# A change to a kernel

A Trainium2 kernel in raw Bass. Each change is traced through the code before it is run; then its result is given, and at the end why.

## The inputs

From the reference program:

~~~python
D_MODEL = 1024
BATCH = 1
SEQ = 256
DEPTH = 2
D_FF = 2816
NORM_EPS = 1e-6
N_BRANCH = 3
RW_HEADS = 8
RW_HEAD_DIM = 64
RW_WIDTH = RW_HEADS * RW_HEAD_DIM
RW_DECAY_RANK = 64
RW_ICL_RANK = 64
RW_VRES_RANK = 32
RW_GATE_RANK = 128
RW_GN_EPS = 64e-5
CV_CHANNELS = 512
CONV_TAPS = 31
CV_LN_EPS = 1e-5
MLA_HEADS = 8
MLA_Q_RANK = 384
MLA_KV_RANK = 256
MLA_NOPE = 64
MLA_ROPE = 32
MLA_QK = MLA_NOPE + MLA_ROPE
MLA_V = 64
ROPE_THETA = 10000.0
Q_BLOCK = 128
RW_COLS = 3 * RW_WIDTH + 2 * RW_DECAY_RANK + 2 * RW_ICL_RANK + RW_GATE_RANK
CV_COLS = 2 * CV_CHANNELS
MLA_COLS = MLA_Q_RANK + MLA_KV_RANK + MLA_ROPE
GATE_COLS = N_BRANCH * D_MODEL
N_IN = RW_COLS + CV_COLS + MLA_COLS + GATE_COLS
kernel_name = 'hybrid_rwkv7_conformer_mla_encoder'
~~~

The reference program's inputs, by name, type and shape:

~~~text
x: float32 [1, 256, 1024]
positions: int32 [1, 256]
norm_ffn1: float32 [2, 1024]
ffn1_w1: float32 [2, 1024, 2816]
ffn1_w3: float32 [2, 1024, 2816]
ffn1_w2: float32 [2, 2816, 1024]
norm_mix: float32 [2, 1024]
w_in: float32 [2, 1024, 6688]
rw_mu: float32 [2, 1920]
rw_w0: float32 [2, 2, 512]
rw_w_up: float32 [2, 2, 64, 512]
rw_a0: float32 [2, 2, 512]
rw_a_up: float32 [2, 2, 64, 512]
rw_g_up: float32 [2, 128, 512]
rw_k_k: float32 [2, 512]
rw_k_a: float32 [2, 512]
rw_r_k: float32 [2, 8, 64]
rw_v0: float32 [1, 512]
rw_v_down: float32 [1, 1024, 32]
rw_v_up: float32 [1, 32, 512]
rw_gn_g: float32 [2, 512]
rw_gn_b: float32 [2, 512]
rw_w_branch: float32 [2, 512, 1024]
cv_dw_w: float32 [2, 31, 512]
cv_dw_b: float32 [2, 512]
cv_ln_g: float32 [2, 512]
cv_ln_b: float32 [2, 512]
cv_w_branch: float32 [2, 512, 1024]
mla_q_norm: float32 [2, 384]
mla_w_uq: float32 [2, 384, 768]
mla_kv_norm: float32 [2, 256]
mla_w_ukv: float32 [2, 256, 1024]
mla_qk_q_g: float32 [2, 96]
mla_qk_k_g: float32 [2, 96]
mla_w_branch: float32 [2, 512, 1024]
w_o: float32 [2, 1024, 1024]
norm_ffn2: float32 [2, 1024]
ffn2_w1: float32 [2, 1024, 2816]
ffn2_w3: float32 [2, 1024, 2816]
ffn2_w2: float32 [2, 2816, 1024]
~~~

## The kernel

This version passes the check below. Parts that the changes do not touch are left out, as marked.

~~~python
import numpy as np
from contextlib import ExitStack
import concourse.bass as bass
import concourse.mybir as mybir
F = mybir.dt.float32
R = mybir.dt.float32r
BF = mybir.dt.bfloat16
ALU = mybir.AluOpType
ACT = mybir.ActivationFunctionType
AX = mybir.AxisListType
P = 128
D = 1024
S = 256
DEPTH = 2
FF = 2816
KC = D // P
NFF = FF // P
NT = S // P
# ... lines 19 to 22 left out
RW = H * HD
RC = RW // P
# ... lines 25 to 33 left out
LEVELS = 6
# ... lines 35 to 45 left out
RAW, HL = 3, 3
# ... lines 47 to 53 left out
BRANCH_ORDER = (2, 1, 0)
# ... lines 55 to 82 left out
def constants():
# ... lines 84 to 115 left out
    lev = np.zeros((P, 2, LEVELS - 1, C))
    for n in range(LEVELS):
# ... lines 118 to 125 left out
    sc = np.ones((P, 2, S))
# ... lines 127 to 135 left out
PIECES = KC
PAIRS = RC
FILL_A = {"latent squares": 12, "latents normed": 24, "squares": 20, "inverse": 10, "turned": 12, "scored": 20}
for _p in range(PAIRS):
# ... lines 140 to 151 stand in the diff
        self.pieces, self.done = 0, 0
    def at(self, point, lag=0):
        assert self.points.pop(0) == point, point
        self.pieces += self.plan[point]
        while self.done < self.pieces // self.unit - lag:
            next(self.work)
            self.done += 1
# ... lines 159 to 163 left out
class Steps:
# ... lines 165 to 167 left out
    def mark(self, key):
        self.n += 1
        assert key not in self.now, key
        self.now[key] = self.n
        return self.sem, 1
    def at(self, key):
        if self.known is None:
            return self.sem, 1
        total, values = self.known[self.name]
        return self.sem, self.layer * total + values[key]
    def counted(self):
        return self.n, self.now
def program(nc, x, pos, stream, vecs, cst_in, msk_in, lora, wuq_in, wukv_in, out, known):
    ctx = ExitStack()
    with ctx:
# ... lines 183 to 199 left out
        gs = sb("gs", [P, 2, S])
# ... lines 201 to 213 left out
        banks = ctx.enter_context(nc.psum_tensor("banks", [P, 8, 512], F))
        bank = [banks[:, i, :] for i in range(8)]
# ... lines 216 to 230 left out
        merged = view(4 * Q1, KC, S)
# ... lines 232 to 269 left out
        kr = view(M0 + 4 * Q1, RC, NT, 2, P)
# ... lines 271 to 273 left out
        tk = view(M0 + 8 * Q1, 3, NT, RW)
# ... lines 275 to 289 left out
        def cc(name, n, at=0, rows=P):
# ... lines 291 to 308 left out
        tile_used = sem("tile_used")
# ... lines 310 to 319 left out
        vec = Steps(sem("vector_step"), "vec", known)
        act = Steps(sem("scalar_step"), "act", known)
        ten = Steps(sem("tensor_step"), "ten", known)
        poo = Steps(sem("pool_step"), "poo", known)
# ... lines 324 to 349 left out
                sp.wait_ge(vec.sem, 1 if known is None else (DEPTH - 1) * known["vec"][0] +
                           known["vec"][1][("residual", 1, m)])
# ... lines 352 to 354 left out
        def _(pool):
# ... lines 356 to 358 left out
            def first_norm(base):
                for c in range(1, KC - 1):
# ... lines 361 to 364 left out
                    nc.gpsimd.tensor_tensor(fsq[:, 0, :], fsq[:, 0, :], fsq[:, c, :], ALU.add).then_inc(first_sums, 1)
            def norm(i):
                for c in range(1, KC - 1):
                    pool.wait_ge(*act.at(("squares", i, c)))
                    if c > 1:
                        pool.wait_ge(*poo.at(("sums", i, c - 1)))
                    settled(pool)
                    nc.gpsimd.tensor_tensor(fsq[:, 0, :], fsq[:, 0, :], fsq[:, c, :], ALU.add)\
                        .then_inc(*poo.mark(("sums", i, c)))
# ... lines 374 to 376 left out
            pool.wait_ge(*vec.at(("g lo", 0, 2)))
# ... lines 378 to 385 left out
            for c in range(KC):
                nc.gpsimd.tensor_tensor(fsq[:, c, :], xT[:, c, :], rstd[:, 1, :], ALU.mult)\
                    .then_inc(*poo.mark(("x normed", c)))
            pool.wait_ge(*vec.at(("h lo", KC - 1)))
            settled(pool)
            nc.gpsimd.memset(upad[:, :, 0:HALF], 0.0).then_inc(*poo.mark("pad left"))
            nc.gpsimd.memset(upad[:, :, HALF + S:], 0.0).then_inc(*poo.mark("pad right"))
            pool.wait_ge(*act.at("cv mean"))
            settled(pool)
            for c in range(RC):
                nc.gpsimd.tensor_tensor(cvo[:, c, :], cvo[:, c, :], cv_st[:, 0, :], ALU.subtract)\
                    .then_inc(*poo.mark(("cv centred", c)))
            pool.wait_ge(*vec.at("cv inverse"))
            pool.wait_ge(*act.at("cv squares"))
            pool.wait_ge(*poo.at(("cv centred", RC - 1)))
            settled(pool)
            for c in range(RC):
                nc.gpsimd.tensor_tensor(cvo[:, c, :], cvo[:, c, :], cv_st[:, 1, :], ALU.mult)\
                    .then_inc(*poo.mark(("cv normed", c)))
            for c in range(RC):
                pool.wait_ge(*act.at(("cv weighted", c)))
                settled(pool)
                nc.gpsimd.tensor_tensor(cvo[:, c, :], cvo[:, c, :], cv_sq[:, c, :], ALU.mult)\
                    .then_inc(*poo.mark(("cv act", c)))
            for c in range(RC):
                pool.wait_ge(*act.at(("u hi", 1, c)))
                pool.wait_ge(*poo.at(("cv act", c)))
                settled(pool)
                nc.gpsimd.tensor_tensor(c_lo[:, c, :], cvo[:, c, :], c_hi[:, c, :].bitcast(F), ALU.subtract)\
                    .then_inc(*poo.mark(("u", 1, c)))
            norm(2)
            pool.wait_ge(*vec.at(("hx lo", 2, KC - 1)))
# ... lines 418 to 426 left out
        def _(pe):
# ... lines 428 to 454 left out
            def norm(i):
# ... lines 456 to 459 left out
                else:
                    pe.wait_ge(*act.at(("squares", i, KC - 1)))
                    pe.wait_ge(*poo.at(("sums", i, KC - 2)))
# ... lines 463 to 465 left out
            def ffn(f, tile0):
# ... lines 467 to 478 left out
                for b in range(KC * NFF):
# ... lines 480 to 483 left out
                    if m == 0:
                        pe.wait_ge(*vec.at(("g lo", f, j)))
# ... lines 486 to 496 left out
            first_tiles(lambda k: vec.at(("hx lo", 1, k)), hx_hi, hx_lo,
# ... lines 498 to 502 left out
            def tile_pieces(n, o):
                pe.wait_ge(lo_ready, L * TILES + n + 1 + RAW)
                for k in range(KC):
                    if n == T_CV:
                        pe.wait_ge(*vec.at(("h lo", k)))
# ... lines 508 to 511 left out
                    yield
            def fill_a():
                for n in range(T_CV, T_BR):
                    if n < T_RW:
# ... lines 516 to 518 left out
                        yield from tile_pieces(n, bank[6 + c % 2][:, e * S:(e + 1) * S])
                    else:
                        i = n - T_RW
                        if i < 2:
                            pe.wait_ge(*vec.at(("glu", RC - 2 + i)))
                        else:
                            pe.wait_ge(*act.at(("column", n - 2)))
# ... lines 526 to 534 stand in the diff
                        if late:
                            pe.wait_ge(*vec.at(("merge", BRANCH_ORDER[back // KC], back % KC)))
                            yield from tile_pieces(gates + e, bank[bank0 + (c + e) % nb][:, S:2 * S])
                    pe.wait_ge(lo_ready, L * TILES + y + 1 + RAW)
                    for e in range(2):
                        back = KC * order + c + e - nb
                        if back >= 0 and not late:
# ... lines 542 to 548 stand in the diff
                            if e == 1 and k == RC - 1:
                                last.then_inc(tile_used, 1)
                            yield
                    if not late:
                        for e in range(2):
                            yield from tile_pieces(gates + e, bank[bank0 + (c + e) % nb][:, S:2 * S])
            def fill_r():
                pe.wait_ge(*act.at(("column", T_VD - 1)))
# ... lines 557 to 563 stand in the diff
            fa.at("latent squares")
            pe.wait_ge(*act.at("latent squares"))
            for a, b, o in ((0, QC, 0), (QC, QC + KVC, S)):
                for c in range(a, b):
                    m = TE.matmul(bank[0][:, o:o + S], cc("ones", P), sq_lat[:, c, :], start=c == a, stop=c == b - 1)
            m.then_inc(*ten.mark("latent norms"))
            fa.at("latents normed")
# ... lines 571 to 592 left out
            m.then_inc(*ten.mark("k turned"))
# ... lines 594 to 610 left out
            m.then_inc(*ten.mark("sums"))
# ... lines 612 to 634 left out
            m.then_inc(*ten.mark("q turned"))
# ... lines 636 to 710 left out
            for d in range(2):
                if d == 0:
# ... lines 713 to 716 left out
                    m.then_inc(*ten.mark("key sums"))
# ... lines 718 to 737 left out
                    pe.wait_ge(*vec.at("values"))
# ... lines 739 to 744 left out
                pe.wait_ge(*vec.at(("kr kk", d)))
# ... lines 746 to 753 left out
                for i in range(3):
                    if i:
                        pe.wait_ge(*vec.at(("bt" if i == 1 else "kt", d)))
                    for t in range(NT):
# ... lines 758 to 761 left out
                        m.then_inc(*ten.mark(("tk", d, q)))
                fr.at(("tk", d))
                pe.wait_ge(*act.at(("tk", d, 5)))
                pe.wait_ge(*vec.at(("kr", d)))
                for q in QUADS:
# ... lines 767 to 769 left out
                    order = [(*m, t, e) for t in range(NT) for i in range(2) for m in members(q)[i::2]
                             for e in range(2)]
                    for x, h, r, j, t, e in order:
# ... lines 773 to 775 left out
                    for x, h, r, j, t, e in order:
# ... lines 777 to 779 left out
                    m.then_inc(*ten.mark(("pairs", d, q)))
                    for x, h, r, j, t, e in order:
# ... lines 782 to 786 left out
                    m.then_inc(*ten.mark(("turned pairs", d, q)))
                    fr.at(("pairs", d, q))
                both = [(x, t, i, slice(HD * i, HD * i + HD), slice(HD - HD * i, P - HD * i))
                        for x in range(4) for t in range(NT) for i in range(2)]
                for lv in range(1, LEVELS):
                    for q in QUADS:
                        pe.wait_ge(*vec.at(("g2", d, 1) if lv == 1 and q == 0 else ("mn", d, q, lv - 1)))
                        settled(pe)
                        for x, t, i, e, f in both:
# ... lines 796 to 801 stand in the diff
                        for x, t, i, e, f in both:
                            o = slice((x * NT + t) * C, (x * NT + t + 1) * C)
                            if lv < LEVELS - 1:
                                TE.matmul(bank[3 * q + 1 + i][e, o], mn[f, i, 4 * q + x, t, :], zz[f, 4 * q + x, t, :],
# ... lines 806 to 808 left out
                        m.then_inc(*ten.mark(("mz", d, q, lv)))
# ... lines 810 to 816 left out
                for q in QUADS:
                    pe.wait_ge(*vec.at(("mn", d, q, LEVELS - 1)))
                    settled(pe)
                    for x, h, _, _ in members(q):
                        for t in range(NT):
                            for i, (e, f) in enumerate(halves):
                                m = TE.matmul(bank[3 * q + 1][e, (x % 4 * NT + t) * C:(x % 4 * NT + t + 1) * C],
                                              mn[f, i, x, t, :], tk[f, 0, t, h * HD:(h + 1) * HD],
# ... lines 825 to 867 left out
                if d == 0:
                    pe.wait_ge(*act.at(("sw", 1)))
                    lora(1, 1, (2, 5))
                    pe.wait_ge(*vec.at(("conv", *CONV_TAPS[-1][::-1])))
# ... lines 872 to 907 left out
            m.then_inc(*ten.mark("gn mean"))
# ... lines 909 to 916 left out
            pe.wait_ge(*act.at("gn squares"))
            for j in range(RC):
                m = TE.matmul(bank[0][0:H, 0:S], cc("es", H, j * SUMS), tB[:, j, :], start=j == 0, stop=j == RC - 1)
            m.then_inc(*ten.mark("gn sums"))
            fr.at("gn sums")
            pe.wait_ge(*vec.at("gn inverse"))
# ... lines 923 to 926 left out
            m.then_inc(*ten.mark("gn spread"))
            for _ in branch_pieces(2, 0, 4, 4, u_hi, u_lo):
                pass
            pe.wait_ge(*vec.at(("merge", 0, KC - 3)))
            first_tiles(lambda k: vec.at(("m lo", k)), m_hi, m_lo,
                        [(L * TILES + T_WO + e, (T_WO + e) % HL, bank[4 + e][:, 0:S], True) for e in range(2)])
            for c in range(2, KC):
                pe.wait_ge(*vec.at(("x mixed", c - 4) if c >= 4 else ("merge", 0, KC - 4 + c)))
# ... lines 935 to 943 left out
        def _(sc):
            SE = nc.scalar
            def hi(L, m):
                sc.wait_ge(raw_in[m % RAW], (L * (TILES // RAW) + (m // RAW + 1)) * 16)
                sc.wait_ge(tile_used, L * TILES + (m + 1))
                SE.copy(whi[:, m % HL, :], raw[:, m % RAW, :]).then_inc(hi_ready, 1)
# ... lines 950 to 959 left out
            def used(n):
                sc.wait_ge(tile_used, L * TILES + n + 1 + HL)
            def chunk(i, c):
# ... lines 963 to 968 left out
                sc.wait_ge(*vec.at(("residual", 0, c) if i == 1 else ("x mixed", c)))
                SE.mul(hx_hi[:, c, :], xT[:, c, :], vv("norm_mix" if i == 1 else "norm_ffn2", c))\
                    .then_inc(*act.mark(("hx hi", i, c)))
# ... lines 972 to 978 left out
            def ffn(f, tile0):
                def sig(j):
                    sc.wait_ge(*vec.at(("ab", f, j)))
                    SE.activation(g_s[:, j % 2, :], ab[:, j % 3, 0, :], ACT.Sigmoid).then_inc(*act.mark(("sig", f, j)))
                def g_round(j):
                    sc.wait_ge(*vec.at(("glu", f, j)))
                    SE.copy(gg[:, j, 0, :], g_f[:, j % 2, :]).then_inc(*act.mark(("g hi", f, j)))
# ... lines 986 to 997 left out
                for n in range(NFF):
# ... lines 999 to 1001 left out
                    if f == 0 and n == ROPE_AT + 11:
# ... lines 1003 to 1006 left out
                        SE.preload_act_table(ACT.Sigmoid)
            def h_round(c):
                sc.wait_ge(*poo.at(("x normed", c)))
                SE.mul(h_hi[:, c, :], fsq[:, c, :], vv("norm_mix", c)).then_inc(*act.mark(("h hi", c)))
            ffn(0, T_FFN1)
            hi(L, T_MLA + HL)
            root(1)
            hi(L, T_MLA + 1 + HL)
            hi(L, T_MLA + 2 + HL)
            for a, b in ((0, 2), (2, 5), (5, KC)):
                for c in range(a, b):
                    h_round(c)
                hi(L, T_MLA + (3 if a == 0 else 4 if a == 2 else 5) + HL)
            def fill_a():
                for n in range(T_CV, T_BR):
                    src = bank[6 + (n - T_RW) % 2]
                    used(n)
                    if n < T_RW:
                        if (n - T_CV) % 2:
# ... lines 1026 to 1028 left out
                            SE.activation(gs[:, c % 2, :], bank[6 + c % 2][:, S:2 * S], ACT.Sigmoid)\
                                .then_inc(*act.mark(("column", n)))
                    elif n < T_VD:
                        i = n - T_RW
                        sc.wait_ge(*(vec.at(("mixed", i - 4) if i >= 4 else "pp edges")))
                        SE.copy(pp[:, i % 4, 1:S + 1], src[:, 0:S])
                        SE.mul(pt[:, i % 4, :], src[:, 0:S], mus[:, 0, i:i + 1]).then_inc(*act.mark(("column", n)))
                    else:
                        sc.wait_ge(*vec.at(("mixed", N_RW - 1)))
                        SE.copy(wag[0:32, 3, :], src[0:32, 0:S]).then_inc(*act.mark(("column", n)))
                    hi(L, n + HL)
                    yield
            def branch_tiles(order, b, bank0, nb):
# ... lines 1042 to 1047 stand in the diff
                    yield
                    for e in range(2):
                        back = KC * order + c + e - 2
                        if back >= 0:
                            sc.wait_ge(*vec.at(("merge", BRANCH_ORDER[back // KC], back % KC)))
                        else:
                            sc.wait_ge(*vec.at(("glu", RC + back)))
                        used(n + 2 if order == 2 else n + 1 + e)
                        SE.activation(gs[:, e, :], bank[bank0 + (c + e) % nb][:, S:2 * S], ACT.Sigmoid)\
                            .then_inc(*act.mark(("gate", b, c + e)))
                        if order < 2 or e == 1:
                            hi(L, n + 1 + e + HL)
                        if order == 2 and c + e >= 2:
                            m_round(c + e - 2)
                        yield
            def m_round(c):
                sc.wait_ge(*vec.at(("merge", 0, c)))
                SE.copy(m_hi[:, c, :], merged[:, c, :]).then_inc(*act.mark(("m hi", c)))
            def fill_r():
                yield from branch_tiles(0, 2, 6, 2)
                yield from branch_tiles(1, 1, 6, 2)
            fa = Filling(FILL_A, fill_a(), PIECES)
            fr = Filling(FILL_R, fill_r(), PIECES)
# ... lines 1071 to 1074 left out
            fa.at("latent squares")
# ... lines 1076 to 1079 left out
            fa.at("latents normed")
            pairs = lambda b: bank[b].rearrange("p (j t) -> p j t", j=2)
            for g in range(2):
                sc.wait_ge(*ten.at(("k", g)))
                SE.copy(kn[:, 2 * g:2 * g + 2, :], pairs(2 + g)).then_inc(*act.mark(("k", g)))
# ... lines 1085 to 1087 left out
            SE.copy(qr, pairs(0)).then_inc(*act.mark("q rotary"))
            sc.wait_ge(*act.at("q rotary"))
            SE.activation(qr_sq, qr, ACT.Square)
            for g in range(2):
                sc.wait_ge(*ten.at(("q", g)))
                SE.copy(qn[:, 2 * g:2 * g + 2, :], pairs(4 + g)).then_inc(*act.mark(("q", g)))
# ... lines 1094 to 1099 left out
            fa.at("squares")
            sc.wait_ge(*ten.at("sums"))
# ... lines 1102 to 1104 left out
            fa.at("inverse")
            fa.at("turned")
# ... lines 1107 to 1113 left out
                    SE.activation(prob[p % 2][:, e, t, :], bank[e][:, t * S:(t + 1) * S], ACT.Exp,
                                  bias=mx[:, p % 2, i:i + 1], scale=SCALE, accum_out=mx[:, p % 2, 4 + i:5 + i])\
                        .then_inc(*act.mark(("exp", p, i)))
            def u_round(j):
# ... lines 1118 to 1142 stand in the diff
            SE.preload_act_table(ACT.Sqrt)
            sc.wait_ge(*ten.at("key sums"))
            SE.activation(rn_rw[0:H, 0, :], bank[4][0:H, 0:S], ACT.Sqrt).then_inc(*act.mark("key rms"))
            SE.preload_act_table(ACT.Sigmoid)
            fr.at("key sums")
            def sw(d, two_banks):
                sc.wait_ge(*ten.at(("lora", d, 0)))
                for c in range(RC):
                    m = SE.activation(tA[:, c, :], bank[two_banks[c // 2]][:, (c % 2) * S:(c % 2 + 1) * S], ACT.Sigmoid,
                                      bias=vv("w0", d * RC + c))
                m.then_inc(*act.mark(("sw", d)))
            def icl(d, two_banks):
                sc.wait_ge(*ten.at(("lora", d, 1)))
                for c in range(RC):
                    m = SE.activation(tB[:, c, :], bank[two_banks[c // 2]][:, (c % 2) * S:(c % 2 + 1) * S], ACT.Sigmoid,
# ... lines 1158 to 1171 left out
            for d in range(2):
                if d == 0:
# ... lines 1174 to 1177 left out
                    for c in range(RC):
                        m = SE.activation(nu[:, c, :], bank[4 + c // 2][:, (c % 2) * S:(c % 2 + 1) * S], ACT.Sigmoid,
                                          bias=vv("v0", c))
                    m.then_inc(*act.mark("nu"))
                    SE.activation(wag[:, 2, :], wag[:, 2, :], ACT.Sigmoid).then_inc(*act.mark("wag gate"))
                    fr.at("nu")
                if d == 0:
                    exps_of(0)
                    ends(0)
                    SE.preload_act_table(ACT.Sigmoid)
                if d == 0:
                    fr.at("values")
# ... lines 1190 to 1193 left out
                fr.at(("kr", d))
                for q in range(6):
                    sc.wait_ge(*ten.at(("tk", d, q)))
                    SE.copy(tk[:, q // NT, q % NT, :], bank[q][:, :]).then_inc(*act.mark(("tk", d, q)))
                fr.at(("tk", d))
                if d:
                    for c in range(RC):
                        sc.wait_ge(*poo.at(("cv normed", c)))
                        SE.activation(cv_sq[:, c, :], cvo[:, c, :], ACT.Sigmoid, bias=vv("ln_b", c), scale=vv("ln_g", c))\
# ... lines 1203 to 1207 left out
                                              scale=vv("ln_g", i)).then_inc(*act.mark(("cv weighted", i)))
                if d:
                    for c in range(RC):
                        sc.wait_ge(*poo.at(("cv act", c)))
# ... lines 1212 to 1217 stand in the diff
                    SE.copy(slots(gv, q), bank[3 * q]).then_inc(*act.mark(("gv", d, q)))
                for q in QUADS:
                    sc.wait_ge(*ten.at(("x", d, q)))
                    SE.copy(slots(xs, q), bank[3 * q + 1]).then_inc(*act.mark(("x", d, q)))
# ... lines 1222 to 1235 left out
                if d == 0:
                    sc.wait_ge(*poo.at(("cv centred", RC - 1)))
                    SE.activation(cv_sq, cvo, ACT.Square).then_inc(*act.mark("cv squares"))
                fr.at(("state", d, 2))
                if d == 0:
# ... lines 1241 to 1245 left out
                    SE.preload_act_table(ACT.Sigmoid)
            fr.at("sums over")
            sc.wait_ge(*vec.at("gn centred"))
            SE.activation(tB, osum, ACT.Square).then_inc(*act.mark("gn squares"))
            SE.preload_act_table(ACT.Sqrt)
            sc.wait_ge(*ten.at("gn sums"))
            SE.activation(rn_rw[0:H, 1, :], bank[0][0:H, 0:S], ACT.Sqrt, bias=cc("eps", 1, 1, H), scale=1.0 / HD)\
                .then_inc(*act.mark("gn rms"))
# ... lines 1254 to 1256 left out
            for c in range(RC):
                sc.wait_ge(*vec.at(("rw out", c)))
                SE.copy(u_hi[:, c, :], osum[:, c, :]).then_inc(*act.mark(("u hi", 0, c)))
# ... lines 1260 to 1271 left out
        def _(ve):
            V = nc.vector
            TT, TS, STT = V.tensor_tensor, V.tensor_scalar, V.scalar_tensor_tensor
            def lo(L, m):
                ve.wait_ge(hi_ready, L * TILES + (m + 1))
                TT(wlo[:, m % HL, :], raw[:, m % RAW, :], whi[:, m % HL, :].bitcast(F), ALU.subtract)\
                    .then_inc(lo_ready, 1)
            for i in range(RAW):
                V.memset(gs[:, 0, i:i + 1], 0.0).then_inc(lo_ready, 1)
# ... lines 1281 to 1293 left out
            def used(n):
                ve.wait_ge(tile_used, L * TILES + n + 1 + HL)
            def hx_rest(i, c):
# ... lines 1297 to 1300 left out
                else:
                    ve.wait_ge(*act.at(("hx hi", i, c)))
                m = STT(hx_lo[:, c, :], xT[:, c, :], vv(w, c), hx_hi[:, c, :].bitcast(F), ALU.mult, ALU.subtract)
                m.then_inc(*((first_lo, 1) if i == 0 else vec.mark(("hx lo", i, c))))
# ... lines 1305 to 1349 left out
            def ffn(f, tile0):
# ... lines 1351 to 1359 left out
                def g_rest(j):
                    ve.wait_ge(*act.at(("g hi", f, j)))
                    TT(gg[:, j, 1, :], g_f[:, j % 2, :], gg[:, j, 0, :].bitcast(F), ALU.subtract)\
                        .then_inc(*vec.mark(("g lo", f, j)))
# ... lines 1364 to 1403 left out
            def h_rest(c):
                ve.wait_ge(*act.at(("h hi", c)))
                STT(h_lo[:, c, :], fsq[:, c, :], vv("norm_mix", c), h_hi[:, c, :].bitcast(F), ALU.mult, ALU.subtract)\
                    .then_inc(*vec.mark(("h lo", c)))
# ... lines 1408 to 1413 left out
            lo(L, T_MLA + 2 + HL)
            latent(2)
            for i, a, b in ((3, 0, 2), (4, 2, 5), (5, 5, KC)):
                for c in range(a, b):
                    h_rest(c)
                lo(L, T_MLA + i + HL)
# ... lines 1420 to 1422 left out
            def shift_mix(i):
# ... lines 1424 to 1427 left out
                TT(nb[:, c, :], pp[:, c, 0:S], pp[:, c, 2:S + 2], ALU.add).then_inc(*vec.mark(("sum", i)))
                ve.wait_ge(*vec.at(("sum", i)))
                STT(dst[:, c, :], nb[:, c, :], mus[:, 1, i:i + 1], pt[:, c, :], ALU.mult, ALU.add)\
                    .then_inc(*vec.mark(("mixed", i)))
            def fill_a():
                for n in range(T_CV, T_BR):
                    if T_RW <= n < T_VD:
                        shift_mix(n - T_RW)
                    lo(L, n + HL)
                    if n < T_RW and (n - T_CV) % 2:
                        c = (n - T_CV) // 2
                        ve.wait_ge(*act.at(("column", n)))
                        ve.wait_ge(*poo.at("pad right"))
                        TT(upad[:, RC - 1 - c, HALF:HALF + S], gs[:, c % 2, :], bank[6 + c % 2][:, 0:S], ALU.mult)\
                            .then_inc(*vec.mark(("glu", c)))
                    if n >= T_RW:
                        conv(2)
                    yield
            def branch_tiles(order, b, bank0, nb):
# ... lines 1447 to 1452 stand in the diff
                    yield
                    for e in range(2):
                        ve.wait_ge(*act.at(("gate", b, c + e)))
                        y = bank[bank0 + (c + e) % nb][:, 0:S]
                        if order == 0:
                            if c + e == 0:
                                ve.wait_ge(*vec.at(("mixed", N_RW - 1)))
                            TT(merged[:, c + e, :], gs[:, e, :], y, ALU.mult).then_inc(*vec.mark(("merge", b, c + e)))
                        else:
                            TT(gs[:, e, :], gs[:, e, :], y, ALU.mult).then_inc(*vec.mark(("gated", b, c + e)))
                            ve.wait_ge(*vec.at(("gated", b, c + e)))
                            TT(merged[:, c + e, :], merged[:, c + e, :], gs[:, e, :], ALU.add)\
                                .then_inc(*vec.mark(("merge", b, c + e)))
                        if order < 2 or e == 1:
                            lo(L, n + 1 + e + HL)
                        if order == 2 and c + e >= 2:
                            m_rest(c + e - 2)
                        yield
            def fill_r():
                yield from branch_tiles(0, 2, 6, 2)
                yield from branch_tiles(1, 1, 6, 2)
            def m_rest(c):
                ve.wait_ge(*act.at(("m hi", c)))
                TT(m_lo[:, c, :], merged[:, c, :], m_hi[:, c, :].bitcast(F), ALU.subtract)\
                    .then_inc(*vec.mark(("m lo", c)))
            taps = list(CONV_TAPS)
            def conv(count):
                for t, c in [taps.pop(0) for _ in range(min(count, len(taps)))]:
                    src = upad[:, RC - 1 - c, t:t + S]
                    if t == 0:
                        ve.wait_ge(*vec.at(("glu", c)))
                        m = TS(cvo[:, c, :], src, vv("cv_w", c * TAPS), vv("cv_b", c), ALU.mult, ALU.add)
                    else:
                        ve.wait_ge(*vec.at(("conv", c, t - 1)))
                        m = STT(cvo[:, c, :], src, vv("cv_w", c * TAPS + t), cvo[:, c, :], ALU.mult, ALU.add)
                    m.then_inc(*vec.mark(("conv", c, t)))
            fa = Filling(FILL_A, fill_a(), PIECES)
# ... lines 1490 to 1506 left out
            ve.wait_ge(*ten.at("k turned"))
# ... lines 1508 to 1510 left out
            TT(kr0, kr0, krt, ALU.add).then_inc(*vec.mark("k rotated"))
# ... lines 1512 to 1517 left out
            pairs = lambda b: bank[b].rearrange("p (j t) -> p j t", j=2)
            ve.wait_ge(*ten.at("q rotary spread"))
            STT(qr, qr, vv("qk_q_r"), pairs(1), ALU.mult, ALU.mult).then_inc(*vec.mark("q rotary normed"))
            ve.wait_ge(*ten.at("k rotary spread"))
            ve.wait_ge(*vec.at("k rotated"))
            TT(kro, pairs(3), kr0.unsqueeze(1).broadcast_to([P, 2, S]), ALU.mult).then_inc(*vec.mark("k rotary normed"))
            for g in range(2):
                ve.wait_ge(*ten.at(("k spread", g)))
                STT(kn[:, 2 * g:2 * g + 2, :], kn[:, 2 * g:2 * g + 2, :], vv("qk_k_n"), pairs(4 + g), ALU.mult, ALU.mult)\
                    .then_inc(*vec.mark(("k normed", g)))
            two = lambda a: a[:, :].unsqueeze(1).broadcast_to([P, 2, S])
            ve.wait_ge(*ten.at("q turned"))
            TT(qrt, pairs(1), two(sinT), ALU.mult).then_inc(*vec.mark("q sine part"))
            TT(qr, qr, two(cosT), ALU.mult).then_inc(*vec.mark("q cosine part"))
            ve.wait_ge(*vec.at("q cosine part"))
            TT(qr, qr, qrt, ALU.add).then_inc(*vec.mark("q rotated"))
            for g in range(2):
                ve.wait_ge(*ten.at(("q spread", g)))
                STT(qn[:, 2 * g:2 * g + 2, :], qn[:, 2 * g:2 * g + 2, :], vv("qk_q_n"), pairs(2 - 2 * g),
                    ALU.mult, ALU.mult).then_inc(*vec.mark(("q normed", g)))
            fa.at("turned")
# ... lines 1539 to 1552 left out
            def u_rest(j):
                ve.wait_ge(*act.at(("u hi", 2, j)))
                TT(u_lo[:, j, :], bank[4 + j % 2][:, 0:S], u_hi[:, j, :].bitcast(F), ALU.subtract)\
                    .then_inc(*vec.mark(("u", 2, j)))
# ... lines 1557 to 1573 stand in the diff
            TS(rn_rw[0:H, 0, :], rn_rw[0:H, 0, :], 1e-12, None, ALU.max).then_inc(*vec.mark("key floor"))
            ve.wait_ge(*vec.at("key floor"))
            V.reciprocal(rn_rw[0:H, 0, :], rn_rw[0:H, 0, :]).then_inc(*vec.mark("key inverse"))
            fr.at("key sums")
            kr_kk = kr[:, :, :, 0, :].rearrange("p c t (e n) -> p (c t) e n", e=2)[:, :, ::-1, :]
            by_chunks = lambda a: a.rearrange("p c (t e n) -> p (c t) e n", e=2, t=NT)
            kr_r = kr[:, :, :, 1, :]
            by_tile = lambda a: a.rearrange("p c (t q) -> p c t q", t=NT)
            def decays(d):
                ve.wait_ge(*act.at(("sw", d)))
                for c in range(RC):
# ... lines 1585 to 1587 left out
                    m = V.tensor_tensor_scan(o_, m_, s_, 0.0, ALU.mult, ALU.add)
# ... lines 1589 to 1591 left out
            def products_kk(d):
                ve.wait_ge(*act.at(("wx", d)))
                TT(kr_kk, by_chunks(kk), by_chunks(tD), ALU.mult).then_inc(*vec.mark(("kr kk", d)))
            def kdir(d):
                return kk if d else kds
            def rates(d):
# ... lines 1598 to 1601 left out
                for c in range(RC):
                    m = TS(kt[:, c, :], tB[:, c, :], -1.0, vv("k_a", c), ALU.add, ALU.mult)
                m.then_inc(*vec.mark(("ka", d)))
            def keys(d):
                ve.wait_ge(*vec.at(("ka", d)))
                if d:
                    ve.wait_ge(*vec.at(("kr kk", d)))
                STT(kdir(d), kt, 1.0, k_, ALU.add, ALU.mult).then_inc(*vec.mark(("kdir", d)))
# ... lines 1610 to 1613 left out
            for d in range(2):
                if d == 0:
# ... lines 1616 to 1627 left out
                    STT(v_, v_diff, vv("keep"), v_, ALU.mult, ALU.add).then_inc(*vec.mark("values"))
# ... lines 1629 to 1640 left out
                TT(kr_r, by_tile(r_), by_tile(tA), ALU.mult).then_inc(*vec.mark(("kr", d)))
                fr.at(("kr", d))
                ve.wait_ge(*vec.at(("kt", d)))
                ve.wait_ge(*vec.at(("kr", d)))
# ... lines 1645 to 1648 left out
                for q in QUADS:
                    quad = slice(4 * q, 4 * q + 4)
                    ve.wait_ge(*ten.at(("pairs", d, q)))
# ... lines 1652 to 1656 left out
                    ve.wait_ge(*ten.at(("turned pairs", d, q)))
# ... lines 1658 to 1669 left out
                    TT(mn4, mn4, one.unsqueeze(1).unsqueeze(1).broadcast_to([P, 2, 4 * NT, C]), ALU.add)\
                        .then_inc(*vec.mark(("mn", d, q, 0)))
                    fr.at(("pairs", d, q))
                for lv in range(1, LEVELS):
                    o = LEV + (d * (LEVELS - 1) + lv - 1) * C
                    mask = msk[:, o:o + C].unsqueeze(1).broadcast_to([P, 4 * NT, C])
                    for q in QUADS:
                        ve.wait_ge(*ten.at(("z", d, q, lv)))
                        TT(zz[:, 4 * q:4 * q + 4].rearrange("p x t n -> p (x t) n"),
                           bank[3 * q].rearrange("p (x n) -> p x n", n=C), mask, ALU.mult)\
                            .then_inc(*vec.mark(("z", d, q, lv)))
                    if d == 0:
                        conv(4)
                    elif lv == 1:
                        TT(v_diff, v_, vfirst[:, :, :], ALU.subtract).then_inc(*vec.mark("first difference"))
                    elif lv == 2:
                        ve.wait_ge(*vec.at("first difference"))
                        STT(vfirst[:, :, :], v_diff, vv("first"), vfirst[:, :, :], ALU.mult, ALU.add)\
                            .then_inc(*vec.mark("first values"))
                    elif lv == 3:
                        TT(kds, kds, kk, ALU.add).then_inc(*vec.mark("kds"))
                    elif lv == 4:
                        ve.wait_ge(*vec.at("kds"))
                        for c in range(RC):
                            m = STT(kds[:, c, :], kds[:, c, :], vv("r_k", c), r_[:, c, :], ALU.mult, ALU.mult)
                        m.then_inc(*vec.mark("bonus terms"))
                    for q in QUADS:
                        ve.wait_ge(*ten.at(("mz", d, q, lv)))
# ... lines 1698 to 1703 stand in the diff
                if d == 0:
                    ve.wait_ge(*vec.at(("conv", *CONV_TAPS[-1][::-1])))
                for q in QUADS:
                    ve.wait_ge(*ten.at(("o", d, q)))
                    half = lambda n: banks[:, 3 * q:3 * q + 2, n * S:(n + 1) * S].rearrange("p e (x n) -> p e x n", n=C)
                    w = kr[:, 2 * q:2 * q + 2].rearrange("p j t i (e n) -> p (j t) i e n", e=2)[:, :, 1]
# ... lines 1710 to 1714 left out
                    else:
                        TT(w, w, half(1), ALU.add).then_inc(*vec.mark(("o", d, q)))
# ... lines 1717 to 1749 left out
            ve.wait_ge(*ten.at("gn mean"))
# ... lines 1751 to 1754 left out
            m.then_inc(*vec.mark("gn centred"))
# ... lines 1756 to 1760 left out
            ve.wait_ge(*act.at("gn rms"))
            V.reciprocal(rn_rw[0:H, 1, :], rn_rw[0:H, 1, :]).then_inc(*vec.mark("gn inverse"))
            fr.at("gn sums")
            ve.wait_ge(*ten.at("gn spread"))
            ve.wait_ge(*vec.at("bonus"))
            ve.wait_ge(*vec.at("gn centred"))
            half_bank = lambda b0, c: bank[b0 + c // 2][:, (c % 2) * S:(c % 2 + 1) * S]
            for i in range(RC + 3):
                if i < RC:
                    c = i
                    STT(osum[:, c, :], osum[:, c, :], vv("gn_g", c), half_bank(0, c), ALU.mult, ALU.mult)\
                        .then_inc(*vec.mark(("gn normed", c)))
                if 0 <= i - 1 < RC:
                    c = i - 1
                    ve.wait_ge(*vec.at(("gn normed", c)))
                    STT(osum[:, c, :], osum[:, c, :], vv("gn_b", c), tC_[:, c, :], ALU.add, ALU.add)\
                        .then_inc(*vec.mark(("gn bonus", c)))
                if 0 <= i - 2 < RC:
# ... lines 1779 to 1781 left out
                    ve.wait_ge(*vec.at(("gn bonus", c)))
                    TT(osum[:, c, :], osum[:, c, :], half_bank(2, c), ALU.mult).then_inc(*vec.mark(("rw out", c)))
                if i >= 3:
                    c = i - 3
                    ve.wait_ge(*act.at(("u hi", 0, c)))
# ... lines 1787 to 1793 left out
            for c in range(KC):
                used(T_WO + c)
                TT(xT[:, c, :], xT[:, c, :], bank[4 + c % 4][:, 0:S], ALU.add).then_inc(*vec.mark(("x mixed", c)))
# ... lines 1797 to 1805 left out
def laid_out(inputs):
# ... lines 1807 to 1815 left out
    for l in range(DEPTH):
# ... lines 1817 to 1835 left out
            T[T_CV + 2 * c] = col(w_in, RW_COLS + c * P)
            T[T_CV + 2 * c + 1] = col(w_in, RW_COLS + CV + c * P)
        for order, b in enumerate(BRANCH_ORDER):
            t0 = T_BR + order * (RC + KC)
# ... lines 1840 to 1846 stand in the diff
        for c in range(KC):
            T[T_WO + c] = col(a["w_o"][l], c * P)
        def put(name, v, at=0):
            v = v.reshape(-1, P).T if v.size % P == 0 else np.pad(v, (0, P - v.size))[:, None]
# ... lines 1851 to 1899 left out
~~~

## The check

Each version is built for the chip and then run in the instruction-level simulator with its race detector on. The run must end, and the outputs must be finite and agree with the reference within bounds. A version can fail by a data race, a semaphore race, a deadlock, NaN or inf, wrong values, a read of memory that it has not written, or a refusal by the build. The simulator fills memory that was never written with NaN and refuses most reads of bytes that still belong to an earlier tile. The race detector takes semaphore waits and drains, with what follows from them, as order. Queue order serves between TensorE's matmuls and transposes, except in the row-tile case below; on another engine it does not order a compute instruction's write after an earlier compute instruction's read, whatever the distance. It also counts as data races, when nothing orders them, two engines on one PSUM bank and 32-partition quadrant, reads included; two matmuls from different row tiles of one tiling mode into one bank and quadrant; and two Pool instructions in which different Q7 cores both read or both write the same 16 partitions, the cores being counted from each operand's start partition. A wait on an engine's compute instruction covers its earlier compute instructions. Most reads of SBUF or PSUM bytes last written under another tensor's name are refused, padding included.

## Change 1, to the kernel above

~~~diff
--- before.py
+++ after.py
@@ -140,12 +140,17 @@
     FILL_A.update({("pair", _p): 8, ("turned pair", _p): 6, ("mixed pair", _p): 9 + _p % 2})
 FILL_R = {"key sums": 6, "decay": 8, "nu": 5, "values": 13}
 for _d in range(2):
-    FILL_R.update({("kr", _d): (14, 4)[_d], ("tk", _d): (4, 6)[_d], ("pairs", _d, 0): (5, 12)[_d],
-                   ("pairs", _d, 1): (6, 14)[_d], ("x", _d): (4, 20)[_d], ("o", _d): (3, 16)[_d]})
+    FILL_R.update({("kr", _d): (14, 4)[_d], ("tk", _d): (4, 6)[_d], ("pairs", _d, 0): (4, 12)[_d],
+                   ("pairs", _d, 1): (4, 12)[_d]})
+    FILL_R.update({("level", _d, lv): (1, 2)[_d] for lv in range(1, LEVELS)})
+    FILL_R.update({("x", _d): (4, 16)[_d], ("o", _d): (3, 12)[_d]})
     FILL_R.update({("state", _d, i): n for i, n in enumerate(((2, 4, 4), (10, 8, 6))[_d])})
-FILL_R.update({"sums over": 8, "gn sums": 10})
+FILL_R.update({"sums over": 8, "gn sums": 8})
+FILL_R["pairs", 0, 1] += PIECES * 2 * (RC + KC) - sum(FILL_R.values())
 assert sum(FILL_A.values()) == PIECES * (T_BR - T_CV)
 assert sum(FILL_R.values()) == PIECES * 2 * (RC + KC)
+def gates_first(order, c):
+    return order == 2 or (order == 1 and c == 0)
 class Filling:
     def __init__(self, plan, work, unit):
         self.plan, self.work, self.unit, self.points = plan, work, unit, list(plan)
@@ -526,9 +531,9 @@
                         yield from tile_pieces(n, bank[6 + i % 2][:, 0:S])
             def branch_pieces(order, b, bank0, nb, hi, lo):
                 t0 = T_BR + order * (RC + KC)
-                late = order == 2
                 for c in range(0, KC, 2):
                     n = t0 + 3 * (c // 2)
+                    late = gates_first(order, c)
                     y, gates = (n + 2, n) if late else (n, n + 1)
                     for e in range(2):
                         back = KC * order + c + e - nb
@@ -542,7 +547,7 @@
                             pe.wait_ge(*vec.at(("merge", BRANCH_ORDER[back // KC], back % KC)))
                         for k in range(RC):
                             if late and c + e == 0:
-                                pe.wait_ge(*vec.at(("u", b, k)))
+                                pe.wait_ge(*(vec if b == 0 else poo).at(("u", b, k)))
                             w = slice((RC * e + k) * P, (RC * e + k + 1) * P)
                             last = products(bank[bank0 + (c + e) % nb][:, 0:S], whi[:, y % HL, w], wlo[:, y % HL, w],
                                             hi[:, k, :], lo[:, k, :], k == 0, k == RC - 1)
@@ -557,7 +562,6 @@
                 pe.wait_ge(*act.at(("column", T_VD)))
                 pe.wait_ge(*vec.at(("u", 2, RC - 1)))
                 yield from branch_pieces(0, 2, 6, 2, u_hi, u_lo)
-                pe.wait_ge(*poo.at(("u", 1, RC - 1)))
                 yield from branch_pieces(1, 1, 6, 2, c_hi, c_lo)
             fa = Filling(FILL_A, fill_a(), 1)
             fr = Filling(FILL_R, fill_r(), 1)
@@ -796,6 +800,7 @@
                             m = TE.matmul(bank[3 * q][f, (x * NT + t) * C:(x * NT + t + 1) * C],
                                           g1[e, 4 * q + x, t, 0, :], mn[e, i, 4 * q + x, t, :], start=True, stop=True)
                         m.then_inc(*ten.mark(("z", d, q, lv)))
+                    fr.at(("level", d, lv))
                     for q in QUADS:
                         pe.wait_ge(*vec.at(("z", d, q, lv)))
                         settled(pe)
@@ -1042,6 +1047,17 @@
                 t0 = T_BR + order * (RC + KC)
                 for c in range(0, KC, 2):
                     n = t0 + 3 * (c // 2)
+                    if order == 1 and c == 0:
+                        for e in range(2):
+                            sc.wait_ge(*vec.at(("merge", BRANCH_ORDER[0], KC - 2 + e)))
+                            used(n + e)
+                            SE.activation(gs[:, e, :], bank[bank0 + e][:, S:2 * S], ACT.Sigmoid)\
+                                .then_inc(*act.mark(("gate", b, e)))
+                            hi(L, n + e + HL)
+                            yield
+                        hi(L, n + 2 + HL)
+                        yield
+                        continue
                     hi(L, n + HL)
                     if order == 2:
                         hi(L, n + 1 + HL)
@@ -1118,25 +1134,25 @@
                 sc.wait_ge(*ten.at(("attended", j)))
                 SE.copy(u_hi[:, j, :], bank[4 + j % 2][:, 0:S]).then_inc(*act.mark(("u hi", 2, j)))
             exps(0)
-            fa.at("scored", 1)
+            fa.at("scored")
             for p in range(PAIRS):
                 if p + 1 < PAIRS:
                     exps(p + 1)
-                fa.at(("pair", p), 1)
+                fa.at(("pair", p))
                 if p >= 2:
                     sc.wait_ge(*ten.at(("attended", p - 2)))
                 for e in range(2):
                     sc.wait_ge(*ten.at(("probT", p, e)))
                     SE.copy(probT[p % 2][:, e, :, :], bank[2 + e][:, :].rearrange("p (b t) -> p b t", b=2))\
                         .then_inc(*act.mark(("probT", p, e)))
-                fa.at(("turned pair", p), 1)
+                fa.at(("turned pair", p))
                 if p == PAIRS - 1:
                     for c in range(RC):
                         sc.wait_ge(*vec.at(("mixed", RC + c)))
                         m = SE.activation(tA[:, c, :], k_[:, c, :], ACT.Square, scale=vv("k_k", c))
                     m.then_inc(*act.mark("key squares"))
                 u_round(p)
-                fa.at(("mixed pair", p), 1)
+                fa.at(("mixed pair", p))
             fa.finish()
             sc.wait_ge(*vec.at(("mixed", N_RW - 1)))
             SE.activation(wag[:, 0, :], wag[:, 0, :], ACT.Tanh).then_inc(*act.mark("wag"))
@@ -1212,6 +1228,8 @@
                         SE.copy(c_hi[:, c, :], cvo[:, c, :]).then_inc(*act.mark(("u hi", 1, c)))
                 for q in QUADS:
                     fr.at(("pairs", d, q))
+                for lv in range(1, LEVELS):
+                    fr.at(("level", d, lv))
                 slots = lambda a, q: a[:, 4 * q:4 * q + 4].rearrange("p x t n -> p (x t n)")
                 for q in QUADS:
                     sc.wait_ge(*ten.at(("gv", d, q)))
@@ -1447,6 +1465,21 @@
                 t0 = T_BR + order * (RC + KC)
                 for c in range(0, KC, 2):
                     n = t0 + 3 * (c // 2)
+                    if order == 1 and c == 0:
+                        for e in range(2):
+                            lo(L, n + e + HL)
+                            yield
+                        used(n + 2)
+                        for e in range(2):
+                            ve.wait_ge(*act.at(("gate", b, e)))
+                            TT(gs[:, e, :], gs[:, e, :], bank[bank0 + e][:, 0:S], ALU.mult)\
+                                .then_inc(*vec.mark(("gated", b, e)))
+                            ve.wait_ge(*vec.at(("gated", b, e)))
+                            TT(merged[:, e, :], merged[:, e, :], gs[:, e, :], ALU.add)\
+                                .then_inc(*vec.mark(("merge", b, e)))
+                        lo(L, n + 2 + HL)
+                        yield
+                        continue
                     lo(L, n + HL)
                     if order == 2:
                         lo(L, n + 1 + HL)
@@ -1557,17 +1590,17 @@
             conv(6)
             pair_max(0)
             pair_probs(0)
-            fa.at("scored", 1)
+            fa.at("scored")
             for p in range(PAIRS):
                 if p + 1 < PAIRS:
                     pair_max(p + 1)
-                fa.at(("pair", p), 1)
+                conv(4)
+                fa.at(("pair", p))
                 if p + 1 < PAIRS:
                     pair_probs(p + 1)
-                fa.at(("turned pair", p), 1)
+                fa.at(("turned pair", p))
                 u_rest(p)
-                fa.at(("mixed pair", p), 1)
-                conv(4)
+                fa.at(("mixed pair", p))
             fa.finish()
             TT(v_diff, vfirst[:, :, :], v_, ALU.subtract).then_inc(*vec.mark("v difference"))
             ve.wait_ge(*act.at("key rms"))
@@ -1698,6 +1731,7 @@
                         m4 = mn[:, :, 4 * q:4 * q + 4].rearrange("p i x t n -> p i (x t n)")
                         TT(m4, m4, banks[:, 3 * q + 1:3 * q + 3, :], ALU.subtract)\
                             .then_inc(*vec.mark(("mn", d, q, lv)))
+                    fr.at(("level", d, lv))
                 if d == 0:
                     conv(len(taps))
                 fr.at(("x", d))
@@ -1840,7 +1874,7 @@
             w = a[("rw_w_branch", "cv_w_branch", "mla_w_branch")[b]][l]
             for c in range(0, KC, 2):
                 n = t0 + 3 * (c // 2)
-                y, gates = (n + 2, n) if order == 2 else (n, n + 1)
+                y, gates = (n + 2, n) if gates_first(order, c) else (n, n + 1)
                 T[y] = np.concatenate([col(w, c * P), col(w, (c + 1) * P)], 1)
                 for e in range(2):
                     T[gates + e] = col(w_in, m0 + MLA_COLS + b * D + (c + e) * P)
~~~

### Trace

1. The hunks in order.
   - FILL_R: "pairs" entries become (4, 12), and five ("level", d, lv) points are added. "x", "o" and "gn sums" shrink, a remainder goes to ("pairs", 0, 1), and `gates_first` is new.
   - PE `branch_pieces`: `late` is now per pair c, so order 1, c=0 puts both gate tiles ahead of the y tile (banks 6 and 7). The `u` wait takes `poo` for b=1.
   - `fill_r`: the up-front wait on `("u", 1, RC - 1)` goes away.
   - PE level loop: `fr.at(("level", d, lv))` between the z and mz matmuls.
   - Scalar `branch_tiles`: a special pair for order 1, c=0 (gs, banks 6/7, `hi`).
   - Scalar: the lag of 1 is dropped at the `fa` points, and level points are added in a row after "pairs".
   - Vector `branch_tiles`: the matching special pair (gs, merged, `lo`).
   - Vector: lag dropped, `conv(4)` moved earlier, level points added after each level.
   - Host `laid_out`: the tile order follows `gates_first`.

2. Plan sums. The head is 6+8+5+13 = 32.
   - d=0: 14+4+4+4+5+4+3+10 = 48.
   - d=1: 4+6+12+12+10+16+12+24 = 96.
   - Tail: 8+8 = 16. The total is 192 = 8·2·12, so the remainder is 0 and both asserts hold.
   - Insertion order per d is kr, tk, pairs 0, pairs 1, level 1..5, x, o, state. The three engines call the points in that order, so `self.points.pop(0) == point` holds.

3. Yields. PE per pair: 2·8 gate pieces plus 2·4 y pieces = 24. Scalar and Vector special pairs yield 2+1 = 3 each, as the ordinary pair does. The counts agree.

4. Tile layout. For order 1, c=0 the host puts y at n+2 and gates at n, n+1, and PE reads the same indices. The values match.

5. Does a level point deadlock? PE fills at level lv before mz, while Vector fills after waiting for mz, so PE may rely only on Vector's previous point.
   - Cumulative pieces: tk0 50, pairs 54 and 58, levels 59..63, x 67, o 70, states 72, 76, 80, kr1 84, tk1 90, pairs 102 and 114, levels 116, 118, 120, 122, 124.
   - Piece 96 (tile 12, first gate of order 1) waits for merge (2, 6), Vector tile 10, which is done at 90//8 = 11 tiles.
   - Piece 104 waits for merge (2, 7), tile 11, done at 102//8 = 12.
   - Pieces 118 and 119 end tile 14 at level 3. Vector runs tile 14 at level 3 (120//8 = 15).
   - Piece 120 at level 4 waits for merge (1, 0), already made by then. No cycle appears.

6. Does the `poo` wait form a cycle? Pool's ("u", 1, c) waits on ("u hi", 1, c), which Scalar issues before its `fr.at(("pairs", 1, 0))`. PE meets this wait at piece 112, inside the (1, 1) fill. Scalar's earlier work needs none of that, so no cycle arises. c=0, e=0 waits for all four k in turn before use, so e=1 is covered too.

7. Dropped lag and moved conv. Cumulative `fa` pieces at "scored" are 12+24+20+10+12+20 = 98, so 12 tiles are done. That includes glu tiles 1, 3, 5, 7, so a `t == 0` wait on glu is met even with conv earlier. Each engine consumes only tiles whose PE pieces belong to the same or an earlier point.

8. SBUF buffer gs in the special pair. Scalar waits for merge (2, 6+e) before writing `gs[:, e, :]`, which covers Vector's last read. Vector waits on act gate before multiplying. The slot is ordered.

9. PSUM banks in the special pair. Scalar does `used(n + e)` and then reads `bank[bank0 + e][:, S:2 * S]`. For e=0 that is bank 6 columns 256..511 once tile 12 (pieces 96..103) has ended. PE goes on: pieces 104..111 to bank 7, then piece 112, the first y product, to `bank[bank0 + (c + e) % nb][:, 0:S]`, which is bank 6 columns 0..255. Is piece 112 held until Scalar's read of bank 6 is over?

10. The PE waits between piece 103 and piece 112, all inside the ("pairs", 1, 1) fill (pieces 102..113):
    - `vec.at(("merge", 2, 7))`: made in Vector's tile 11, with no wait on the sigmoid of tile 12.
    - `lo_ready` for tile 13: produced in Vector's tile 10.
    - `lo_ready` for y = tile 14: produced by `lo(L, n + HL)` at tile 11, whose hi also comes at Scalar's tile 11, before the sigmoid.
    - `if back >= 0 and not late`: skipped, since late is true here.
    - `poo.at(("u", 1, k))`: follows Scalar's "u hi", which stands before `fr.at(("pairs", 1, 0))`. Scalar runs tile 12 only at ("pairs", 1, 1), since 102//8 = 12 leaves tiles 0..11 done and 114//8 = 14 adds 12 and 13.
    None of these follows the sigmoid of gate 0. Nothing orders Scalar's read of bank 6 against PE's write to it. Lines 508 to 511 are left out and hold the products of `tile_pieces`; the printed waits before them give no cover.

11. Does the separate column half save it? No. The Trainium skill's page "PSUM — Partial Sum Buffer" puts the hazard at bank × quadrant, disjoint columns of one bank included, and the check counts the same. Both accesses cover all 128 partitions.

12. The order 2 form for comparison: Scalar waits `used(n + 2)`, so both its gate reads come after the y tile. The old order 1 form wrote y first and the gates last, and the next y of that bank waited for a merge. The new pair uses gates first with the early `used(n + e)`, which has neither cover.

13. Bank 7: y for e=1 starts at piece 116, at level 2. PE there has waited for ("mn", 1, q, 1), which follows Vector's `lo` calls for tiles 12 and 13; these wait on hi issued after both sigmoids. Bank 7 is therefore ordered, and only bank 6, pieces 112 and 113, is exposed.

14. Weighing. Plan sums, tile order, SBUF reuse and the fill waits close. The one fault is Scalar's sigmoid read of bank 6 against PE's y matmuls into bank 6, unordered in each layer and close in time, since the sigmoid starts when piece 103 ends and PE reaches 112 eight pieces later. The forecast is a data race by PSUM bank conflict.

Verdict before the run: it fails with a data race (chance of passing: 14 in 100).

### Result

The version failed with a data race.

~~~text
PsumBankConflict: PSUM bank conflict (core 0): PE WRITE(banks) and the earlier Activation READ(banks) both use PSUM bank 6, partitions 0-31, and nothing orders them: the earlier instruction is Activation instruction #356 and engine PE is only synchronized with Activation instructions through #355.
Prior Instruction I-10219 : ACT Activation wait:S[tile_used]>=R[Activation_tmp_10216] out=[dt.float32@gs_set:[[512, 128], [1, 256]]] in=[dt.float32@banks_set+3328:[[4096, 128], [1, 256]], 0, 1, 0] func=ActivationFunctionType.Sigmoid  update:S[scalar_step]++1
Current Instruction I-5112 :  PE Matmult wait:S[pool_step]>=R[PE_tmp_5109] out=[dt.float32@banks_set+3072:[[4096, 128], [1, 256]]] in=[dt.float32r@hx_set+2048:[[4096, 128], [1, 256]], dt.float32r@whi_set+2048:[[3072, 128], [1, 128]]] start_tensor_calc=True stop_tensor_calc=False tile_size=(128, 128) tile_position=(0, 0) 
~~~

## Trying a fix

Steps 9 and 10 found this fault. Activation instruction #356 is the sigmoid of gate 0, reading bank 6 columns 256..511; PE, synchronized through #355, writes columns 0..255 at piece 112 after only its `pool_step` wait. PE needs act's `("gate", b, e)` before y.

~~~diff
--- before.py
+++ after.py
@@ -546,4 +546,6 @@
                         if back >= 0 and not late:
                             pe.wait_ge(*vec.at(("merge", BRANCH_ORDER[back // KC], back % KC)))
+                        if late and order == 1:
+                            pe.wait_ge(*act.at(("gate", b, e)))
                         for k in range(RC):
                             if late and c + e == 0:
~~~

The wait puts each y product after the sigmoid that read its bank; for bank 7 it repeats order that step 13 already found. A cycle is the new risk. Both sigmoids need only tiles 12 and 13, which end at piece 111, and merges (2, 6) and (2, 7), made before. Order 2 stays exempt, since its sigmoids wait for the y tile and would deadlock. Left-out lines, or a race that the first one hid, could still fail the run. Chance of passing: 84 in 100.

The patched version passed the check.

The pass confirms the order that the wait adds at bank 6, with no deadlock; the patched version was not run on a chip. The patch cures the fault. It keeps the gates-first layout and the level points; at bank 7 it repeats order, so `e == 0` might do, untested. "Only its `pool_step` wait" is false: merge and `lo_ready` waits precede. "Need only tiles 12 and 13" omits the `raw_in` wait before the second sigmoid.

## Why change 1 failed

The deciding rule is in the check's text and in the Trainium skill's page "PSUM — Partial Sum Buffer": a TensorE write and a ScalarE read of one bank and quadrant need an order, even on disjoint columns.

Before the change, order 1 wrote y first, and the next y in a bank waited for a merge that follows the gate's sigmoid.

On a chip, by the same page, an overlap in time raises `PSUM_COLLISION` and gives wrong data; whether they overlap was not run.

The trace in hindsight. The forecast was right. Steps 9 and 10 decided it: they name the bank, the columns and the missing wait.

Step 10: "produced by `lo(L, n + HL)` at tile 11" is false. That line gives tile 12 (9+3); tile 14 comes from `lo(L, n + 1 + e + HL)` with n = 9, e = 1.

Step 13: "only bank 6, pieces 112 and 113, is exposed" is false. The level 1 fill takes 114 and 115, also bank 6, after waits on `g2`, `("mn", 1, 1, 0)` and Pool's `("u", 1, k)` for k = 2 and 3. Vector issues that `mn` before its fill of tiles 12 and 13, and none of these waits is shown to follow the sigmoid, so 112 to 115 are exposed. The step's order for bank 7 holds.

Step 5: "already made by then" is false as a statement of order. Vector makes merge (1, 0) in its level 3 fill, after the `("mn", 1, q, 3)` for which PE waits at level 4, so PE's own wait at piece 120 is what holds it. Vector's fill there needs only PE pieces up to 119, so the step's finding of no cycle stands.

The result confirms the missing order at bank 6. Step 10 leaves lines 508 to 511 unseen, and the message settles that they give no cover. In the patched version the wait stands before all four k of each y product, so it covers 114 and 115 as well.

To carry over. When a change reverses which half of a shared PSUM bank TensorE fills first, check that the second write and the other engine's read of the first half are ordered, whichever comes first, since disjoint columns do not separate them.
